# A change to a kernel

A Trainium2 kernel in Tile. Each change is traced through the code before it is run; then its result is given, and at the end why.

## The inputs

From the reference program:

~~~python
D_MODEL = 2048
BATCH = 1
SEQ = 256
DEPTH = 1
NSA_HEADS = 8
NSA_KV_HEADS = 2
NSA_GROUP = NSA_HEADS // NSA_KV_HEADS
HEAD_DIM = 128
NSA_DIM = NSA_HEADS * HEAD_DIM
NSA_KV_DIM = NSA_KV_HEADS * HEAD_DIM
CMP_BLOCK = 32
CMP_STRIDE = 16
SEL_BLOCK = 64
SEL_TOPK = 16
WINDOW = 512
WIN_Q_BLOCK = 128
SEL_Q_BLOCK = 64
ROPE_THETA = 10000.0
FORCE_SCORE = 1e9
DN_HEADS = 8
DN_HEAD_DIM = 128
DN_DIM = DN_HEADS * DN_HEAD_DIM
DN_CHUNK = 64
CONV_K = 4
D_FF = -(-(8 * D_MODEL) // (3 * 256)) * 256
NORM_EPS = 1e-6
NEG_INF = -1e30
IN_SPLITS = (NSA_DIM, 6 * NSA_KV_DIM, 3 * NSA_HEADS, 3 * DN_DIM, DN_DIM, DN_HEADS, DN_HEADS, 2 * D_MODEL)
N_IN = sum(IN_SPLITS)
kernel_name = 'hybrid_nsa_gdn_block'
_drawn_inputs = setup_inputs
def setup_inputs(seed: int = 0) -> dict:
    key = jax.random.key(seed)
    ks = jax.random.split(key, 24)
    def nrm(k, shape, fan_in):
        return jax.random.normal(k, shape, jnp.float32) * fan_in ** -0.5
    def gain(k, shape):
        return 1.0 + 0.02 * jax.random.normal(k, shape, jnp.float32)
    dt = jnp.exp(jax.random.uniform(ks[5], (DEPTH, DN_HEADS), jnp.float32, math.log(1e-3), math.log(1e-1)))
    return {
        'x': jax.random.normal(ks[0], (BATCH, SEQ, D_MODEL), jnp.float32),
        'norm1_w': gain(ks[1], (DEPTH, D_MODEL)),
        'w_in': nrm(ks[2], (DEPTH, D_MODEL, N_IN), D_MODEL),
        'conv_w': nrm(ks[3], (DEPTH, CONV_K, 1, 3 * DN_DIM), CONV_K),
        'a_log': jnp.log(jax.random.uniform(ks[4], (DEPTH, DN_HEADS), jnp.float32, 1.0, 16.0)),
        'dt_bias': dt + jnp.log(-jnp.expm1(-dt)),
        'dn_norm_w': gain(ks[6], (DEPTH, DN_HEAD_DIM)),
        'cmp_pe_k': 0.02 * jax.random.normal(ks[7], (DEPTH, CMP_BLOCK, HEAD_DIM), jnp.float32),
        'cmp_w1_k': nrm(ks[8], (DEPTH, CMP_BLOCK * HEAD_DIM, HEAD_DIM), CMP_BLOCK * HEAD_DIM),
        'cmp_w2_k': nrm(ks[9], (DEPTH, HEAD_DIM, HEAD_DIM), HEAD_DIM),
        'cmp_pe_v': 0.02 * jax.random.normal(ks[10], (DEPTH, CMP_BLOCK, HEAD_DIM), jnp.float32),
        'cmp_w1_v': nrm(ks[11], (DEPTH, CMP_BLOCK * HEAD_DIM, HEAD_DIM), CMP_BLOCK * HEAD_DIM),
        'cmp_w2_v': nrm(ks[12], (DEPTH, HEAD_DIM, HEAD_DIM), HEAD_DIM),
        'w_up_nsa': nrm(ks[13], (DEPTH, NSA_DIM, D_MODEL), NSA_DIM),
        'w_up_dn': nrm(ks[14], (DEPTH, DN_DIM, D_MODEL), DN_DIM),
        'w_o': nrm(ks[15], (DEPTH, D_MODEL, D_MODEL), D_MODEL),
        'norm2_w': gain(ks[16], (DEPTH, D_MODEL)),
        'w_ffn_gate': nrm(ks[17], (DEPTH, D_MODEL, D_FF), D_MODEL),
        'w_ffn_up': nrm(ks[18], (DEPTH, D_MODEL, D_FF), D_MODEL),
        'w_ffn_down': nrm(ks[19], (DEPTH, D_FF, D_MODEL), D_FF),
        'norm_f_w': gain(ks[20], (D_MODEL,)),
    }
def setup_inputs(seed=0):
    import zlib
    import numpy as np
    out = dict(_drawn_inputs(seed))
    spreads = {}
    factors = {'norm1_w': 4.38,
     'dn_norm_w': 8.0,
     'cmp_pe_k': 64.0,
     'cmp_pe_v': 64.0,
     'norm2_w': 13.811,
     'norm_f_w': 8.253}
    for name, (base, spread) in spreads.items():
        noise = np.random.default_rng([zlib.crc32(name.encode()), seed]).standard_normal(out[name].shape)
        drawn = base * np.exp(spread * noise) if base else spread * noise
        out[name] = __import__('jax').numpy.asarray(drawn.astype(out[name].dtype))
    for name, factor in factors.items():
        out[name] = (out[name] * factor).astype(out[name].dtype)
    return out
~~~

## The kernel

This version passes the check below. Parts that the changes do not touch are left out, as marked.

~~~python
import math
from contextlib import ExitStack
import concourse.bass as bass
import concourse.tile as tile
from concourse import mybir
F32 = mybir.dt.float32
F32R = mybir.dt.float32r
I32 = mybir.dt.int32
AF = mybir.ActivationFunctionType
OP = mybir.AluOpType
AX = mybir.AxisListType
P = 128
# ... lines 13 to 15 left out
DFF = 5632
NFG = DFF // 512
SEVEN = (18, 19, 20, 21, 10, 11, 12, 13, 14, 15, 16, 17)
LONE = (2, 4, 6, 8, 10)
WO7 = (0, 2, 4, 6)
EPS = 1e-6
ZW = 4288
XW = (4144, 4112, ZW)
# ... lines 24 to 29 stand in the diff
          ("dnw", 128), ("alog", 8), ("dtb", 8)]
def offsets(table):
    o, d = 0, {}
    for n, w in table:
        d[n] = (o, w)
        o += w
    return d, o
class Arena:
# ... lines 38 to 46 left out
    def alloc(self, shape, segs="m", p=P):
        n = math.prod(shape)
        n = (n + 7) // 8 * 8
        for s in segs:
# ... lines 51 to 53 left out
            for i, (o, m) in enumerate(free):
# ... lines 55 to 58 left out
class Buf:
# ... lines 60 to 68 left out
    def free(self):
        f = self.arena.segs[self.seg][1]
        f.append((self.o, self.n))
# ... lines 72 to 78 left out
class Kern:
# ... lines 80 to 84 left out
    def nm(self, s):
        self.uid += 1
        return f"{s}{self.uid}"
    def add(self, gen, lane=0):
        self.lanes[lane].append(gen)
    def pump(self):
        self.pumps += 1
        for q in self.lanes:
            while q:
                try:
                    next(q[0])
                    break
                except StopIteration:
                    q.pop(0)
    def drain(self):
        while any(self.lanes):
# ... lines 101 to 131 stand in the diff
        hi = self.wp.tile([P, 1024], F32R, tag="hi", bufs=self.NH, name=self.nm("hi"))
        lo = self.wp.tile([P, 1088], F32R, tag="lo", bufs=self.NH, name=self.nm("lo"))
        hv = hi[:, :m * w].rearrange("p (k n) -> p k n", n=w)
        lv = lo[:, o:o + m * w].rearrange("p (k n) -> p k n", n=w)
        with self.tc.high_priority(offset=self.HP):
            nc.scalar.activation(hv, v, AF.Copy)
            nc.vector.tensor_tensor(lv, v, hv.bitcast(F32), op=OP.subtract)
        return hv, lv
    def group(self, srcs, acts, w=512, t_outer=False):
        if t_outer:
            ps = [self.aux("mm")[:], self.aux("mm")[:]]
        else:
            bank = self.pmain.tile([P, 2, 512], F32, tag="mm", name=self.nm("mm"))
            ps = [bank[:, t, :] for t in range(2)]
        n = len(srcs)
        tail = []
        for c, src in enumerate(srcs):
            rv = self.load(src, w)
            for h in range(2):
                hv, lv = self.split(rv[h], w)
                parts = []
                for k in range(2):
                    i = c * 4 + h * 2 + k
                    parts.append((w, acts(i), hv, lv, k, i == 0, i == 4 * n - 1))
                if t_outer and 2 * c + h >= 2 * n - 3:
                    tail += parts
                else:
                    for part in parts:
                        for t in range(2):
                            self.nat_mm(ps[t], t, *part)
                self.pump()
        for t in range(2):
            for part in tail:
                self.nat_mm(ps[t], t, *part)
        return ps
# ... lines 167 to 190 stand in the diff
        for ps in self.chunks_t(srcs, acts):
            pass
        if out is None:
            return ps
        self.nc.scalar.activation(out, ps, AF.Copy)
        return out
    def chunks_t(self, srcs, acts):
        nc = self.nc
        ps = self.pmain.tile([P, 2, 512], F32, tag="mm", name=self.nm("mm"))[:, :, 0:256]
        n = len(srcs)
        for c, src in enumerate(srcs):
            rv = self.load(src, 256, nk=8)
            for h in range(2):
                hv, lv = self.split(rv[h], 256, 16 * self.nudge)
                self.nudge = False
                for p in range(3):
                    for k in range(4):
                        a = acts(c * 8 + h * 4 + k)
                        for f in range(2):
                            nc.tensor.matmul(ps[:, f], (hv, hv, lv)[p][:, k, f * P:f * P + P], a[:, p % 2, :],
                                             start=c + h + p + k == 0, stop=c == n - 1 and h + p + k == 6,
                                             skip_group_check=True)
                self.pump()
            yield ps
# ... lines 215 to 220 left out
    def hilo2(self, hi, lo, v):
        self.pin(self.nc.scalar.activation(hi, v, AF.Copy))
        self.nc.vector.tensor_tensor(lo, v, hi.bitcast(F32), op=OP.subtract)
    def nat_mm(self, ps, t, w, a, hv, lv, k, begin, last):
        nc = self.nc
        o = ps[:, :w]
        sl = slice(t * P, (t + 1) * P)
        nc.tensor.matmul(o, a[:, 0, sl], hv[:, k, :], start=begin, stop=False)
        nc.tensor.matmul(o, a[:, 0, sl], lv[:, k, :], start=False, stop=False)
        nc.tensor.matmul(o, a[:, 1, sl], hv[:, k, :], start=False, stop=last)
    def small(self, shape, name, dt=F32, bufs=None):
        kw = {} if bufs is None else dict(tag=name, bufs=bufs)
        tl = self.sp.tile([P] + list(shape), dt, name=self.nm(name), **kw)
        return tl
    def rsqrt(self, v, shape, tag):
# ... lines 236 to 239 left out
        for _ in range(3):
# ... lines 241 to 244 left out
    def pin(self, ins):
        return self.tc.keep_in_program_order(ins)
    def aux(self, name="aux"):
        return self.paux.tile([P, 512], F32, tag="aux", bufs=3, name=self.nm(name))
# ... lines 249 to 254 left out
    def dn_small(self, ab):
        nc, V = self.nc, self.nc.vector
# ... lines 257 to 259 left out
        T = lambda n: self.small(sh, n)
        x, ax, e, den, s, z, q, r, g = [T("dn" + c) for c in "xaedszqrg"]
        eb = T("eb")
        nc.scalar.activation(eb[:], b, AF.Exp, scale=-1.0)
        V.tensor_scalar(eb[:], eb[:], 1.0, None, op0=OP.add)
        self.beta = T("beta")
# ... lines 266 to 270 left out
        nc.scalar.activation(e[:], ax[:], AF.Exp, scale=-1.0)
# ... lines 272 to 283 left out
        for _ in range(7):
# ... lines 285 to 287 left out
        self.gc = T("gc")
        self.egc = T("egc")
# ... lines 290 to 301 left out
        self.brk = T("brk")
        yield
        for _ in range(3):
# ... lines 305 to 313 left out
        for _ in range(6):
            yield
        order = [(t, hg) for t in range(2) for hg in range(2)]
        for i in range(len(order) + 1):
            if i < len(order):
# ... lines 319 to 321 left out
                if t == 0:
                    self.pin(V.tensor_tensor(self.kd[:, hs], E[:, :, 127], self.gc[:, 0, hs], op=OP.subtract))
                for j in range(4):
                    h = hg * 4 + j
                    self.pin(V.tensor_scalar(E[:, j, :], E[:, j, :], self.gc[:, t, h:h + 1], 0.0, op0=OP.subtract, op1=OP.min))
# ... lines 327 to 335 left out
        V = self.nc.vector
# ... lines 337 to 341 left out
    def conv_taps(self, pre, cT, feat0):
        nc, V = self.nc, self.nc.vector
        cw = self.sm["cw"]
        for f in range(4):
            o = (feat0 + f) * 4
            self.pin(nc.scalar.activation(cT[:, f, :], pre[:, f, 0:256], AF.Copy, scale=cw[:, o:o + 1]))
# ... lines 348 to 355 left out
    def prep_k(self, pre, cT, hg):
        nc, V = self.nc, self.nc.vector
# ... lines 358 to 361 left out
        for t in range(2):
# ... lines 363 to 366 left out
            sq = self.ar.alloc([4, 128], "zyxm")
            nc.scalar.activation(sq.ap, bv, AF.Square)
            V.tensor_reduce(ss[:, t, :], sq.ap, axis=AX.X, op=OP.add)
            sq.free()
            banks.append(bv)
# ... lines 372 to 385 left out
        for _ in range(3):
# ... lines 387 to 400 left out
        nc, V = self.nc, self.nc.vector
# ... lines 402 to 446 left out
        for _ in range(2):
# ... lines 448 to 455 left out
        for _ in range(6):
            yield
    def prep_v(self, pre, cT, hg):
        nc, V = self.nc, self.nc.vector
        yield from self.conv_taps(pre, cT, 16 + hg * 4)
        for _ in range(2):
# ... lines 462 to 472 left out
    def prep_q(self, pre, cT, hg):
        nc, V = self.nc, self.nc.vector
# ... lines 475 to 478 left out
        for t in range(2):
# ... lines 480 to 483 left out
            sq = self.ar.alloc([4, 128], "zyxm")
# ... lines 485 to 491 left out
        for _ in range(3):
# ... lines 493 to 502 left out
        for _ in range(2):
            yield
    def dn_main(self):
        nc, V = self.nc, self.nc.vector
# ... lines 507 to 621 left out
    def dn_norm(self, o, t, hg):
        nc, V = self.nc, self.nc.vector
        hs = slice(hg * 4, hg * 4 + 4)
        sq = self.ar.alloc([4, 128], "xwm")
# ... lines 626 to 638 left out
        nc, V = self.nc, self.nc.vector
# ... lines 640 to 649 left out
        nc.scalar.activation(oh, bv, AF.Copy, scale=self.dnwc[:])
        V.scalar_tensor_tensor(ol, bv, self.dnwc[:], oh.bitcast(F32), op0=OP.mult, op1=OP.subtract)
        o.free()
    def rope(self, x):
        V = self.nc.vector
        t = self.ar.alloc([2, 256], "my")
        lo, hi = slice(0, 64), slice(64, 128)
        c, s = (self.cs[n].unsqueeze(1).to_broadcast([P, 2, 256]) for n in ("rc", "rs"))
        self.pin(V.tensor_tensor(t[lo], x[hi], s[hi], op=OP.mult))
        self.pin(V.tensor_tensor(t[hi], x[lo], s[lo], op=OP.mult))
        yield
        self.pin(V.tensor_tensor(x.ap, x.ap, c, op=OP.mult))
        self.pin(V.tensor_tensor(x.ap, x.ap, t.ap, op=OP.add))
        t.free()
        yield
    def nsa_kv(self):
        nc, V = self.nc, self.nc.vector
# ... lines 667 to 675 left out
        for kind, n in ((0, "pek"), (1, "pev")):
            nc.scalar.activation(KH[:, kind, 1024:1056], self.sm[n], AF.Copy)
            V.tensor_tensor(KH[:, kind, 1056:1088], self.sm[n], KH[:, kind, 1024:1056].bitcast(F32), op=OP.subtract)
# ... lines 679 to 681 left out
        for x in (kc, ks, kw):
            for i, _ in enumerate(self.rope(x)):
# ... lines 684 to 697 left out
        for kind in range(2):
            bank = self.paux.tile([P, 512], F32, tag="acc", bufs=1, name=self.nm("hid"))
            for u in range(2):
                rv = self.load(self.t["w1"][kind * 2 + u], 512)
                for h in range(2):
                    hv, lv = self.split(rv[h], 512)
                    for k in range(2):
                        for q in range(2):
# ... lines 706 to 708 left out
                            nc.tensor.matmul(bank[:68, :256], lhs, hv[:, k, cs], start=p == 0, stop=False)
                            nc.tensor.matmul(bank[:68, :256], lhs, lv[:, k, cs], start=False, stop=p == 15)
                    for _ in range(3):
# ... lines 712 to 725 left out
            nc.scalar.activation(y[:], y[:], AF.Tanh, scale=math.sqrt(2.0 / math.pi))
# ... lines 727 to 731 left out
            if kind == 0:
                nc.tensor.matmul(bank[:, :30], self.sm["w2k"], y[:], start=True, stop=True)
                bv = bank[:, :30].rearrange("p (h c) -> p h c", h=2)
                hi, lo = zk[:, 0, :, 256:271], zk[:, 1, :, 256:271]
                nc.scalar.activation(hi, bv, AF.Copy)
                V.tensor_tensor(lo, bv, hi.bitcast(F32), op=OP.subtract)
            else:
# ... lines 739 to 745 left out
                nc.scalar.activation(vcs[0:15], bank[:15, :256], AF.Copy)
                nc.scalar.activation(vcs[64:79], bank[:15, :256], AF.Copy)
                V.tensor_tensor(vcs[32:47], bank[:15, :256], vcs[0:15].bitcast(F32), op=OP.subtract)
    def nsa_q(self):
        nc, V = self.nc, self.nc.vector
        ar = self.ar
        sg, zk = self.gat, self.zk
        self.pin(nc.scalar.activation(sg[:], sg[:], AF.Exp, scale=-1.0))
# ... lines 754 to 762 left out
        for i, x in enumerate(self.qT4):
# ... lines 764 to 775 left out
        def scores(t, h):
            kvh, nk, j = h // 4, P * (t + 1), h % 4
# ... lines 778 to 780 left out
            s = ar.alloc([2, nk])
# ... lines 782 to 795 left out
            V.tensor_reduce(mx[:], s.ap, axis=AX.X, op=OP.max)
            V.tensor_scalar(mx[:], mx[:], -SCALE, None, op0=OP.mult)
            for br in range(2):
                nc.scalar.activation(s[:, br, :], s[:, br, :], AF.Exp, scale=SCALE, bias=mx[:, br:br + 1], accum_out=sm[:, br:br + 1])
# ... lines 800 to 804 left out
        def cmp_softmax(t, kvh):
# ... lines 806 to 808 left out
            V.tensor_reduce(mx[:], sv, axis=AX.X, op=OP.max)
            V.tensor_tensor(sv, sv, self.bc(mx[:], 15), op=OP.subtract)
            nc.scalar.activation(sv, sv, AF.Exp, scale=SCALE)
            V.tensor_reduce(mx[:], sv, axis=AX.X, op=OP.add)
# ... lines 813 to 816 left out
            hi = pw[:, :, 0:64].rearrange("p j (a n) -> p j a n", a=2)[:, :, :, 0:15]
            nc.scalar.activation(hi, sv.unsqueeze(2).to_broadcast([P, 4, 2, 15]), AF.Copy)
            V.tensor_tensor(pw[:, :, 64:79], sv, pw[:, :, 0:15].bitcast(F32), op=OP.subtract)
# ... lines 820 to 826 left out
        def transp(t, h, s):
# ... lines 828 to 834 left out
            nc.scalar.activation(pt.ap, bv[:, 0:2 * nb, :], AF.Copy)
            s.free()
            return pt
        def values(t, h, pt):
            kvh, nb, j = h // 4, t + 1, h % 4
            if j == 0:
                self.ob = self.paux.tile([P, 512], F32, tag="acc", bufs=1, name=self.nm("oacc"))
# ... lines 842 to 848 left out
        def cmp_values(t, kvh):
# ... lines 850 to 856 left out
            nc.scalar.activation(oh, ov, AF.Copy)
            V.tensor_tensor(ol, ov, oh.bitcast(F32), op=OP.subtract)
        heads = [(t, h) for t in range(2) for h in range(8)]
        ss, pts = {}, {}
        for i in range(len(heads) + 5):
# ... lines 862 to 880 left out
            for _ in range(2):
# ... lines 882 to 884 left out
    def build(self):
        ctx, tc, nc, t = self.ctx, self.tc, self.nc, self.t
        V = nc.vector
        self.NH = 3
        self.nudge = False
        self.HP = 600
        self.wp = ctx.enter_context(tc.tile_pool(name="wp", bufs=3))
# ... lines 892 to 896 left out
        self.pmain = ctx.enter_context(tc.tile_pool(name="pmain", bufs=2, space=bass.MemoryType.PSUM))
        self.paux = ctx.enter_context(tc.tile_pool(name="paux", bufs=1, space=bass.MemoryType.PSUM))
        co, cn = offsets(CONSTS)
        so, sn = offsets(SMALLS)
        kept = self.cp.tile([P, 128], F32, name="ident"), self.cp.tile([P, 16], F32, name="n2t")
        loads = []
        self.ones = self.cp.tile([P, 8], F32, name="ones")
        nc.gpsimd.memset(self.ones[:], 1.0)
# ... lines 905 to 913 stand in the diff
        ap_ = actx.enter_context(tc.tile_pool(name="arena", bufs=1))
        self.ar = Arena()
        main = ap_.tile([P, MAIN], F32, name="main")
        views = []
        for n, (table, total), keep in (("consts", (co, cn), kept[0]), ("smalls", (so, sn), kept[1])):
            k = keep.shape[1]
            rest = ap_.tile([P, total - k], F32, name=n)
            loads += [(keep[:], t[n][:, 0:k]), (rest[:], t[n][:, k:])]
            views.append({m: rest[:, o - k:o - k + w] if o else keep[:] for m, (o, w) in table.items()})
# ... lines 923 to 930 left out
        self.ar.add("z", zs_, ZW)
        self.ar.add("w", ws_, 4096)
        self.dn_done = False
        self.odn = self.onsa = None
        self.kT, self.kdn, self.vb, self.qT, self.attnT = {}, {}, {}, {}, {}
        self.cq = self.small([2, 8], "cq")
        xT = self.ar.alloc([16, 256], "x")
        sq = self.ar.alloc([4, 4, 256], "y")
# ... lines 939 to 953 stand in the diff
                        kt = 4 * c + k
                        nw = n1[:, kt:kt + 1]
# ... lines 956 to 962 stand in the diff
            V.tensor_scalar(v[:], ss, 1.0 / D, EPS, op0=OP.mult, op1=OP.add)
            r = self.rsqrt(v[:], [2], name)
            return r
        def row_bcast(r, name):
            bank = self.aux(name)
            for tt in range(2):
                self.pin(nc.tensor.matmul(bank[:, tt * P:(tt + 1) * P], r[:, tt:tt + 1].to_broadcast([P, P]), self.cs["ident"], start=True, stop=True))
# ... lines 970 to 976 left out
        def evac_zab(g, ps):
            w = ZAB_W[g]
            o = 40 if g == 0 else 0
            z0 = sum(ZAB_W[:g]) + o - 40
            for tt in range(2):
                if g == 0:
                    V.tensor_scalar(ab[:, tt, :], ps[tt][:, 0:16], rstd1[:, tt:tt + 1], None, op0=OP.mult)
# ... lines 984 to 998 stand in the diff
            bank = self.aux("ssx")
            for tt in range(2):
                self.pin(nc.tensor.matmul(bank[:, tt:tt + 1], s1[:, tt * P:(tt + 1) * P], self.ones[:, 0:1], start=True, stop=True))
            v = norm_factor(bank[:, 0:2], "r1")
            V.tensor_copy(rstd1[:], v[:])
            xT.free()
            sq.free()
            evac_zab(0, ps[0])
            yield
            evac_zab(1, ps[1])
# ... lines 1009 to 1013 left out
        ps = self.pair(zab[:2], hact, ZAB_W, first)
        self.add(rms1(ps))
        ps = self.group(zab[2], hact, ZAB_W[2])
        evac_zab(2, ps)
# ... lines 1018 to 1038 left out
        unitsw = [([wo(n, g, c) for c in range(2)], scrW[n, i]) for n in range(2) for i, g in enumerate(WO7)]
        def differ(b):
            self.pin(V.tensor_tensor(b[:, 0], b[:, 2], b[:, 0], op=OP.subtract))
            self.pin(V.tensor_tensor(b[:, 2], b[:, 3], b[:, 2], op=OP.subtract))
            yield
            self.pin(V.tensor_tensor(b[:, 3], b[:, 3], b[:, 0], op=OP.subtract))
            self.pin(V.tensor_tensor(b[:, 1], b[:, 1], b[:, 3], op=OP.subtract))
            yield
        def ahead(rounds, segs):
            for begin, units in rounds:
                while self.pumps < begin:
                    yield
                bufs = self.ar.alloc([len(units), 4, 512], segs)
                for j, (srcs, _) in enumerate(units):
                    for c in range(2):
                        self.pin(nc.scalar.dma_start(bufs[:, j, 2 * c:2 * c + 2], srcs[c]))
                    yield
                    yield
                for _ in range(2):
                    yield
                for j in range(len(units)):
                    yield from differ(bufs[:, j])
                for j, (_, dst) in enumerate(units):
                    yield
                    self.pin(nc.scalar.dma_start(dst, bufs[:, j]))
                for _ in range(3):
                    yield
                bufs.free()
        self.add(ahead([(112, unitsw[1:3]), (131, unitsw[4:6])], "m"), 3)
        self.add(ahead([(101, unitsw[0:1]), (112, unitsw[3:4])], "w"), 4)
        self.kvT = [nsaT(g) for g in range(4)]
        self.add(self.nsa_kv(), 1)
        ps = self.group([t["nsav"][c] for c in range(4)], hact)
        self.vn = [self.ar.alloc([512]) for _ in range(2)]
        for tt in range(2):
            nc.scalar.activation(self.vn[tt].ap, ps[tt], AF.Copy, scale=rstd1[:, tt:tt + 1])
# ... lines 1075 to 1078 left out
        for g in range(16):
# ... lines 1080 to 1082 left out
            mg.append(m)
        self.drain()
        v7 = lambda w: w.rearrange("p (m n) -> p m n", n=P)
        temp = lambda n: pb.tile([P, 512], F32, tag="tmp", bufs=4, name=self.nm(n))[:]
        def sums(blk, s):
            a11, a21, a12, a22 = blk
            V.tensor_tensor(s[0], a21, a22, op=OP.add)
            V.tensor_tensor(s[2], a11, a21, op=OP.subtract)
            V.tensor_tensor(s[1], s[0], a11, op=OP.subtract)
            V.tensor_tensor(s[3], a12, s[1], op=OP.subtract)
        def parts(hi, lo, v):
            nc.scalar.activation(hi, v, AF.Copy)
            V.tensor_tensor(lo, v, hi.bitcast(F32), op=OP.subtract)
        def blocks(hi, lo):
            return [hi[:, m] for m in range(7)], [lo[:, m] for m in range(7)]
        def one_left(v, cuts, s=None):
# ... lines 1099 to 1102 left out
            (hi, lo), put = cuts
            put(hi, lo, 0, 2, z1[:, :, 0])
            put(hi, lo, 2, 3, z1[:, 1, 1].unsqueeze(1))
            yield
            put(hi, lo, 3, 7, s)
            yield
        def put(hi, lo, m0, m1, v):
            parts(hi[:, m0:m1], lo[:, m0:m1], v)
        def staged(b, units, lead):
            for _ in range(lead):
                yield
            for srcs, dst in units:
                for c in range(2):
                    self.pin(nc.scalar.dma_start(b[:, 2 * c:2 * c + 2], srcs[c]))
                for _ in range(6):
# ... lines 1118 to 1121 left out
                for _ in range(3):
# ... lines 1123 to 1127 left out
        def halved(v, own=None, keep=lambda i: i):
            m = v.shape[1]
            if own is not None:
                hi, lo = own[:, 0:1024], own[:, 1024:2048]
            else:
                hi = self.wp.tile([P, 1024], F32R, tag="hi", bufs=self.NH, name=self.nm("hi"))
                lo = self.wp.tile([P, 1088], F32R, tag="lo", bufs=self.NH, name=self.nm("lo"))
            hv = hi[:, :m * 512].rearrange("p (k n) -> p k n", n=512)
            lv = lo[:, :m * 512].rearrange("p (k n) -> p k n", n=512)
            with tc.high_priority(offset=self.HP):
                keep(nc.scalar.activation(hv, v, AF.Copy))
                keep(V.tensor_tensor(lv, v, hv.bitcast(F32), op=OP.subtract))
            return hv, lv
        def chunk(*srcs):
            rv = self.raw()[:].rearrange("p (k n) -> p k n", n=512)
            k = 0
            for src in srcs:
                m = src.shape[1]
                nc.sync.dma_start(rv[:, k:k + m], src)
                k += m
            return rv[:, 0:k]
        def banks(acc, prod):
            begun = set()
            def products(*items, last=()):
                hv, lv = items[0][3]
                for bank, ahi, alo, _, k in items:
                    nc.tensor.matmul(bank, ahi, hv[:, k, :], start=id(bank) not in begun, stop=False)
                    nc.tensor.matmul(bank, alo, hv[:, k, :], start=False, stop=False)
                    begun.add(id(bank))
                for i, (bank, ahi, _, _, k) in enumerate(items):
                    end = any(b is bank for b in last) and all(it[0] is not bank for it in items[i + 1:])
                    nc.tensor.matmul(bank, ahi, lv[:, k, :], start=False, stop=end)
# ... lines 1160 to 1162 left out
            def seven(src, scr, factors, end, wide):
                p1, p5, p6, p7 = prod
                hi, lo = factors
                F = lambda bank, m, w, k: (bank, hi[m], lo[m], w, k)
                w = halved(chunk(src[0]))
                products(F(p1, 0, w, 0), F(acc[0], 1, w, 1), last=(p1,) if end else ())
                self.pump()
                yield
                w = halved(chunk(src[1][:, 1:2], scr[:, 1:2]))
                products(F(acc[1], 6, w, 0), F(acc[2], 2, w, 1))
                self.pump()
# ... lines 1174 to 1177 left out
                def whole():
                    w = halved(chunk(scr[:, 0:4:2]))
                    products(F(p5, 3, w, 0), F(p7, 5, w, 1), last=(p5, p7) if end else ())
                    self.pump()
                for part in (whole, short) if wide else (short, whole):
                    part()
                    yield
            return four, seven
        def early(prod, ys):
            p1, p5, p6, p7 = prod
            u, v, w = temp("u"), temp("v"), temp("w")
            nc.scalar.activation(u, p1, AF.Copy)
# ... lines 1190 to 1222 left out
        def merged(g):
# ... lines 1224 to 1228 left out
            for _ in one_left(v.rearrange("p a b -> p (a b)"), (leftw[WO7.index(g)], put), s.ap):
# ... lines 1230 to 1241 left out
        pb = ctx.enter_context(tc.tile_pool(name="pb", bufs=1, reuse_waits="tile"))
# ... lines 1243 to 1248 left out
        hh = self.four(pb, "h2", "h2", 48, 48)
# ... lines 1250 to 1272 left out
        def later(n, *steps):
            for wait, c in steps:
                for _ in range(wait):
# ... lines 1276 to 1424 left out
        def lefts():
# ... lines 1426 to 1449 left out
            hi, zl, yr = v7(ct_[:, 7168:8064]), v7(z2[:, 3584:4224]), v7(yl[:, 3584:3840])
            left[11] = [hi[:, m] for m in range(7)], [zl[:, m] for m in range(5)] + [yr[:, m] for m in range(2)]
            def put9(hi, lo, m0, m1, v):
                for a, b in ((m0, min(m1, 5)), (max(m0, 5), m1)):
                    if a < b:
                        parts(hi[:, a:b], zl[:, a:b] if b <= 5 else yr[:, a - 5:b - 5], v[:, a - m0:b - m0])
            yield from one_left(own[2], ((hi, None), put9))
# ... lines 1457 to 1460 left out
        def scaled(tt, q, eng, by, weighted=True):
# ... lines 1462 to 1464 left out
            elif eng is nc.scalar:
                self.pin(nc.scalar.activation(y, y, AF.Copy, scale=rf[tt][:]))
# ... lines 1467 to 1469 left out
        b1 = self.pmain.tile([P, 2, 512], F32, tag="mm", name=self.nm("mm"))
        one = [b1[:, 0, :], b1[:, 1, :], self.aux("mm")[:], self.aux("mm")[:]]
        b2 = self.pmain.tile([P, 2, 512], F32, tag="mm", name=self.nm("mm"))
        two = [b2[:, 0, :], b2[:, 1, :], self.aux("mm")[:], self.paux.tile([P, 512], F32, tag="acc", bufs=1, name="mmx")[:]]
        self.add(lefts())
        for p in range(2):
            acc, prod = (one, two) if p == 0 else (two, one)
            def last_half(q, w):
                a, sl = fa[q // 2], slice(P, 2 * P)
                hv, lv = w
                for j, bank in enumerate((acc[3], prod[0])):
                    o, cs = bank[:, 256 * j:256 * j + 256], slice(256 * j, 256 * j + 256)
                    for k in range(2):
                        kk = q % 2 * 2 + k
                        nc.tensor.matmul(o, a[:, 0, kk, sl], hv[:, k, cs], start=j == 1 and k == 0, stop=False)
                        nc.tensor.matmul(o, a[:, 0, kk, sl], lv[:, k, cs], start=False, stop=False)
                        nc.tensor.matmul(o, a[:, 1, kk, sl], hv[:, k, cs], start=False, stop=k == 1)
# ... lines 1487 to 1491 left out
            def plain_unit(q):
                for c in range(2):
                    src = chunk(wd(p, plain[q], c))
                    four_of(q, c, halved(src), last=q == NP - 1)
                    if q or c:
                        self.pump()
# ... lines 1498 to 1522 left out
            def weigh_wf():
                for c in range(2):
                    g = 2 * p + c
                    nc.scalar.activation(wf[g], wf[g], AF.Copy, scale=-0.5)
            if p == 0:
# ... lines 1528 to 1535 left out
                for tt in range(2):
                    for c in range(2):
                        y = ys[2 * tt + c]
                        sv, part = sst[:, tt:tt + 1], ssf[:, tt, c:c + 1]
                        V.tensor_tensor(y, acc[2 * tt + c], y, op=OP.add)
                        nc.scalar.activation(junk, y, AF.Square, scale=D ** -0.5, accum_out=part)
                        V.tensor_scalar(sv, part, sv if c else EPS, None, op0=OP.add)
                ys0 = ys
                def weighted():
                    for _ in range(6):
# ... lines 1546 to 1563 left out
            pin(nc.scalar.activation(u, p1, AF.Copy))
# ... lines 1565 to 1580 left out
            def square(i, g, cols=slice(0, 512)):
                part = ssf[:, i // 2, g:g + 1]
                pin(nc.scalar.activation(junk[:, cols], ys[i][:, cols], AF.Square, scale=D ** -0.5, accum_out=part))
                return part
            def more(tt, part):
                sv = sst[:, tt:tt + 1]
                pin(V.tensor_scalar(sv, part, sv, None, op0=OP.add))
            def factor(tt, part):
                sv = sst[:, tt:tt + 1]
                root = self.small([1], f"root{tt}")
                pin(nc.scalar.activation(root[:], part, AF.Sqrt, bias=sv))
                rf[tt] = r = self.small([1], f"rf{tt}")
                more(tt, part)
# ... lines 1594 to 1610 left out
            part = square(0, 0)
            more(0, part)
            part = square(1, 1)
            pin(V.tensor_tensor(ys[3], u, ys[3], op=OP.add))
            pin(V.tensor_tensor(ys[2], u, ys[2], op=OP.add))
            factor(0, part)
# ... lines 1617 to 1623 left out
            part = square(3, 0, a)
# ... lines 1625 to 1627 left out
            more(1, part)
            part = square(3, 1, b)
            factor(1, part)
# ... lines 1631 to 1634 left out
def host_consts(np):
    f = np.float32
    i = np.arange(P)
    ident = np.eye(P, dtype=f)
    utri = (i[:, None] <= i[None, :]).astype(f)
    offmask = (i[:, None] // 32 < i[None, :] // 32).astype(f)
    cm = np.where(i[None, :] <= i[:, None], 0.0, NEG).astype(f)
    sel = np.zeros((P, 2, 2, 15), f)
# ... lines 1643 to 1648 left out
    sel = sel.reshape(P, 60)
    tok = i[:, None, None] + P * np.arange(2)[None, :, None]
    end = np.arange(15)[None, None, :] * 16 + 31
    cmpm = np.where(end <= tok, 0.0, NEG).astype(f).reshape(P, 30)
    anyv = (tok[:, :, 0] >= 31).astype(f)
    inv = f(1.0) / (10000.0 ** (np.arange(0, P, 2) / P)).astype(f)
    ang = (np.arange(S, dtype=f)[:, None] * inv[None, :]).astype(f)
    cos, sin = np.cos(ang).astype(f), np.sin(ang).astype(f)
    rc = np.concatenate([cos, cos], axis=1).T
    rs = np.concatenate([sin, -sin], axis=1).T
    d = dict(ident=ident, utri=utri, offmask=offmask, cm=cm, sel=sel, cmpm=cmpm, anyv=anyv, rc=rc, rs=rs)
    return np.ascontiguousarray(np.concatenate([d[n] for n, _ in CONSTS], axis=1))
def pack(inp):
    import numpy as np
    C = np.ascontiguousarray
    def tiles(w, width):
        K, N = w.shape
        n, nk = N // width, 8 if width == 256 else 4
        c = K // (nk * P)
        return C(w.reshape(c, nk, P, n, width).transpose(3, 0, 2, 1, 4)).reshape(n * c, P, nk, width)
    x = np.asarray(inp["x"])[0]
    w = np.asarray(inp["w_in"])[0]
    g = lambda n: np.asarray(inp[n])[0]
    out = {}
    out["xT"] = C(x.T.reshape(16, P, S).transpose(1, 0, 2))
    out["x"] = C(x.reshape(2, P, D).transpose(1, 0, 2))
    zab = np.concatenate([w[:, 6680:6696], w[:, 2560:2584], w[:, 5656:6680]], axis=1)
    c0 = 0
    for i, n in enumerate(ZAB_W):
        out[f"zab{i}"] = tiles(zab[:, c0:c0 + n], n)
        c0 += n
    out["wdn"] = tiles(np.concatenate([w[:, 3608:5656], w[:, 2584:3608]], axis=1), 256)
    kv = [w[:, 1024 + 256 * i:1280 + 256 * i] for i in range(6)]
    out["nsa"] = tiles(np.concatenate([kv[0], kv[1], kv[2], kv[4], w[:, 0:1024]], axis=1), 256)
    out["nsav"] = tiles(np.concatenate([kv[3], kv[5]], axis=1), 512)
    out["wmg"] = tiles(np.concatenate([w[:, 8744:10792], w[:, 6696:8744]], axis=1), 256)
# ... lines 1685 to 1687 left out
    fg = tiles(g("w_ffn_gate"), 256).reshape(2 * NFG, 1, 2, P, 8, 256)
    fu = tiles(g("w_ffn_up"), 256).reshape(2 * NFG, 1, 2, P, 8, 256)
    out["wfg"] = np.concatenate([fg, fu], axis=1).reshape(NFG * 8, P, 8, 256)
    out["wd"] = tiles(g("w_ffn_down"), 512)
    w1 = [g("cmp_w1_k"), g("cmp_w1_v")]
    out["w1"] = C(np.stack([a.reshape(2, 2, 8, P, P).transpose(1, 3, 2, 0, 4) for a in w1]).reshape(4, P, 4, 512))
    rep = lambda v: np.broadcast_to(v[None, :], (P, v.shape[0]))
    d = dict(
        cw=g("conv_w")[:, 0, :].reshape(4, 24, P).transpose(2, 1, 0).reshape(P, 96),
# ... lines 1697 to 1703 stand in the diff
    return out
def kernel(**inputs):
    import numpy as np
    import concourse.bacc as bacc
    from concourse.bass_utils import run_bass_kernel_spmd
    nc = bacc.Bacc("TRN2", target_bir_lowering=False, num_devices=1)
    arrays, aps = {}, {}
    for name, a in pack(inputs).items():
# ... lines 1712 to 1717 left out
    return r.results[0]["out_y"].reshape(1, S, D)
~~~

## The check

Each version is built for the chip and then run in the instruction-level simulator with its race detector on. The run must end, and the outputs must be finite and agree with the reference within bounds. A version can fail by a data race, a semaphore race, a deadlock, NaN or inf, wrong values, a read of memory that it has not written, or a refusal by the build. The simulator fills memory that was never written with NaN and refuses most reads of bytes that still belong to an earlier tile. Tile gives a tile its slot at its first write; tiles of one tag take their slots in the order in which the code first writes them, while other ready work may be reordered; a deadlock over slots is found when the kernel is built. The race detector takes semaphore waits and drains, with what follows from them, as order. Queue order serves between TensorE's matmuls and transposes, except in the row-tile case below; on another engine it does not order a compute instruction's write after an earlier compute instruction's read, whatever the distance. It also counts as data races, when nothing orders them, two engines on one PSUM bank and 32-partition quadrant, reads included; two matmuls from different row tiles of one tiling mode into one bank and quadrant; and two Pool instructions in which different Q7 cores both read or both write the same 16 partitions, the cores being counted from each operand's start partition. A wait on an engine's compute instruction covers its earlier compute instructions. Most reads of SBUF or PSUM bytes last written under another tensor's name are refused, padding included.

## Change 1, to the kernel above

~~~diff
--- before.py
+++ after.py
@@ -24,6 +24,7 @@
 NEG = -1e30
 SCALE = 128 ** -0.5
 ZAB_W = [354, 354, 356]
+LEAD = 272 + ZAB_W[0] + ZAB_W[1]
 CONSTS = [("ident", 128), ("utri", 128), ("offmask", 128), ("cm", 128), ("sel", 60), ("cmpm", 30),
           ("anyv", 2), ("rc", 256), ("rs", 256)]
 SMALLS = [("n2", 16), ("cw", 96), ("pek", 32), ("pev", 32), ("w2k", 128), ("w2v", 128),
@@ -101,31 +102,49 @@
             self.pump()
     def raw(self):
         return self.wp.tile([P, 1024], F32, tag="raw", bufs=6, name=self.nm("raw"))
-    def load(self, src, w, nk=4, parts=None):
+    def load(self, src, w, nk=4):
         nc = self.nc
         m = nk // 2
         rv = [self.raw()[:, :m * w].rearrange("p (k n) -> p k n", n=w) for _ in range(2)]
-        if parts:
-            for i, (k0, k1) in enumerate(parts):
-                self.on_load(k0, k1)
-                h = k0 // m
-                (nc.scalar if i < 2 else nc.sync).dma_start(rv[h][:, k0 - m * h:k1 - m * h, :], src[:, k0:k1, :])
-        else:
-            for h in range(2):
-                nc.sync.dma_start(rv[h], src[:, m * h:m * h + m, :])
+        for h in range(2):
+            nc.sync.dma_start(rv[h], src[:, m * h:m * h + m, :])
         return rv
-    def split_one(self, rv, w, h, ahead):
-        nc = self.nc
-        hi = self.wp.tile([P, 1024], F32R, tag="hi", bufs=self.NH, name=self.nm("hi"))
-        lo = self.wp.tile([P, 1088], F32R, tag="lo", bufs=self.NH, name=self.nm("lo"))
-        hv = hi[:, :2 * w].rearrange("p (k n) -> p k n", n=w)
-        lv = lo[:, :2 * w].rearrange("p (k n) -> p k n", n=w)
-        with self.tc.high_priority(offset=self.HP):
-            for k in range(2):
-                self.pin(nc.scalar.activation(hv[:, k, :], rv[h][:, k, :], AF.Copy))
-                ahead(2 * h + k)
-                self.pin(nc.vector.tensor_tensor(lv[:, k, :], rv[h][:, k, :], hv[:, k, :].bitcast(F32), op=OP.subtract))
-        return hv, lv
+    def lead(self, first, ps, ws, acts):
+        nc, src, n1, prep = self.nc, first.src, first.n1, first.prep0
+        at = (0, 16, 272, 272 + ws[0], LEAD)
+        raws = []
+        for k in range(4):
+            r = self.raw()
+            for o, e in ((0, at[3]), (at[3], LEAD)) if k == 0 else ((16, LEAD),):
+                nc.sync.dma_start(r[:, o:e], src[k][:, o:e])
+            raws.append(r)
+        first.load(1)
+        halves = {}
+        for k in range(4):
+            r = raws[k]
+            n, x = r[:, 0:16] if k == 0 else n1[:], r[:, 16:272]
+            if k % 2 == 0:
+                for g in range(2):
+                    halves[g] = [self.wp.tile([P, c], F32R, tag=v, bufs=self.NH, name=self.nm(v))[:, :2 * ws[g]].rearrange("p (k n) -> p k n", n=ws[g])
+                                 for v, c in (("hi", 1024), ("lo", 1088))]
+            with self.tc.high_priority(offset=self.HP):
+                if k:
+                    prep(k, n, x)
+                for g in range(2):
+                    w = r[:, at[2 + g]:at[3 + g]]
+                    hi, lo = (v[:, k % 2] for v in halves[g])
+                    self.pin(nc.scalar.activation(hi, w, AF.Copy))
+                    if k == 0 and g == 0:
+                        prep(k, n, x)
+                        self.pin(nc.scalar.activation(n1[:], n, AF.Copy))
+                    self.pin(nc.vector.tensor_tensor(lo, w, hi.bitcast(F32), op=OP.subtract))
+            a = acts(k)
+            for g in range(2):
+                for p in range(3):
+                    for t in range(2):
+                        nc.tensor.matmul(ps[g][t][:, :ws[g]], a[:, p == 1, t * P:(t + 1) * P], halves[g][p // 2][:, k % 2], start=k + p == 0, stop=False)
+                if k % 2:
+                    self.pump()
     def split(self, v, w, o=0):
         nc = self.nc
         m = v.shape[1]
@@ -167,24 +186,22 @@
     def pair(self, srcs, acts, ws, first):
         bank = self.pmain.tile([P, 2, 512], F32, tag="mm", name=self.nm("mm"))
         ps = [[self.aux("mm")[:], self.aux("mm")[:]], [bank[:, t, :] for t in range(2)]]
+        self.lead(first, ps, ws, acts)
         n = len(srcs[0])
-        for c in range(n):
+        for c in range(1, n):
             for g in range(2):
-                w, lead = ws[g], c == 0 and g == 0
-                rv = self.load(srcs[g][c], w, parts=[(0, 1), (1, 2), (2, 4)] if lead else None)
-                if g == (c == 0) and c + 1 < n:
+                w = ws[g]
+                rv = self.load(srcs[g][c], w)
+                if g and c + 1 < n:
                     first.load(c + 1)
                 for h in range(2):
-                    if lead:
-                        hv, lv = self.split_one(rv, w, h, first.prep0)
-                    else:
-                        if g == 0:
-                            first.prep(c, h)
-                        hv, lv = self.split(rv[h], w)
+                    if g == 0:
+                        first.prep(c, h)
+                    hv, lv = self.split(rv[h], w)
                     for k in range(2):
                         i = c * 4 + h * 2 + k
                         for t in range(2):
-                            self.nat_mm(ps[g][t], t, w, acts(i), hv, lv, k, i == 0, i == 4 * n - 1)
+                            self.nat_mm(ps[g][t], t, w, acts(i), hv, lv, k, False, i == 4 * n - 1)
                     self.pump()
         return ps
     def group_t(self, srcs, acts, out=None):
@@ -905,9 +922,8 @@
         warm = self.cp.tile([P, 8], F32, name="warm")
         nc.scalar.activation(warm[:], self.ones[:], AF.Copy)
         n1 = self.cp.tile([P, 16], F32, name="n1t")
-        nc.sync.dma_start(n1[:], t["n1"])
         idle = self.aux("idle")
-        for _ in range(9):
+        for _ in range(7):
             self.pin(nc.tensor.matmul(idle[:, :128], self.ones[:, 0:1].to_broadcast([P, P]), self.ones[:, 1:2].to_broadcast([P, P]), start=True, stop=True))
         actx = ExitStack()
         MAIN = 12288
@@ -939,15 +955,16 @@
         self.cp.tile([P, 72], F32, name="pad")
         hh = self.four(self.hp, "a", "hh", 16, 0)
         class First:
+            src = t["lead"]
             def load(_, c):
-                if c:
-                    nc.sync.dma_start(xT[:, 4 * c:4 * c + 4, :], t["xT"][:, 4 * c:4 * c + 4, :])
-            def part(_, k0, k1):
-                nc.sync.dma_start(xT[:, k0:k1, :], t["xT"][:, k0:k1, :])
-            def prep0(_, k):
-                nw, hi, lo = n1[:, k:k + 1], hh[0][:, 0, k, :], hh[0][:, 1, k, :]
-                self.pin(V.tensor_scalar(hi, xT[:, k, :], nw, None, op0=OP.mult))
-                self.pin(V.scalar_tensor_tensor(lo, xT[:, k, :], nw, hi.bitcast(F32), op0=OP.mult, op1=OP.subtract))
+                nc.sync.dma_start(xT[:, 4 * c:4 * c + 4, :], t["xT"][:, 4 * c:4 * c + 4, :])
+            def prep0(_, k, n, x):
+                nw, hi, lo = n[:, k:k + 1], hh[0][:, 0, k, :], hh[0][:, 1, k, :]
+                if k:
+                    self.pin(nc.scalar.activation(hi, x, AF.Copy, scale=nw))
+                else:
+                    self.pin(V.tensor_scalar(hi, x, nw, None, op0=OP.mult))
+                self.pin(V.scalar_tensor_tensor(lo, x, nw, hi.bitcast(F32), op0=OP.mult, op1=OP.subtract))
             def prep(_, c, h):
                 with tc.high_priority(offset=self.HP):
                     for k in (2 * h, 2 * h + 1):
@@ -956,7 +973,7 @@
                         nc.scalar.activation(hh[c][:, 0, k, :], xT[:, kt, :], AF.Copy, scale=nw)
                         V.scalar_tensor_tensor(hh[c][:, 1, k, :], xT[:, kt, :], nw, hh[c][:, 0, k, :].bitcast(F32), op0=OP.mult, op1=OP.subtract)
         first = First()
-        self.on_load = first.part
+        first.n1 = n1
         hact = lambda k: hh[k // 4][:, :, k % 4, :]
         def norm_factor(ss, name):
             v = self.small([2], name + "v")
@@ -984,15 +1001,17 @@
                     V.tensor_scalar(self.gat[:, tt, :], ps[tt][:, 16:40], rstd1[:, tt:tt + 1], None, op0=OP.mult)
                 nc.scalar.activation(self.zs[:, tt, z0:z0 + w - o], ps[tt][:, o:w], AF.Silu, scale=rstd1[:, tt:tt + 1])
         def squares():
-            for c in range(4):
-                for _ in range(3):
+            for i, wait in enumerate((3, 4, 4, 3)):
+                for _ in range(wait):
                     yield
-                if c == 2:
+                if i == 2:
+                    first.load(0)
                     for dst, src in loads:
                         self.pin(nc.sync.dma_start(dst, src))
-                self.pin(nc.scalar.activation(sq[:, c], xT[:, 4 * c:4 * c + 4, :], AF.Square))
-                if c:
-                    V.tensor_tensor(sq[:, 0], sq[:, 0], sq[:, c], op=OP.add)
+                c = (i + 1) % 4
+                self.pin(nc.scalar.activation(sq[:, i], xT[:, 4 * c:4 * c + 4, :], AF.Square))
+                if i:
+                    V.tensor_tensor(sq[:, 0], sq[:, 0], sq[:, i], op=OP.add)
         def rms1(ps):
             s1 = sq[:, 1, 0, :]
             V.tensor_reduce(s1, sq[:, 0].rearrange("p k n -> p n k"), axis=AX.X, op=OP.add)
@@ -1697,7 +1716,8 @@
         n2=g("norm2_w").reshape(16, P).T,
         pek=g("cmp_pe_k").T, pev=g("cmp_pe_v").T, w2k=g("cmp_w2_k"), w2v=g("cmp_w2_v"),
         dnw=rep(g("dn_norm_w")), alog=rep(g("a_log")), dtb=rep(g("dt_bias")))
-    out["n1"] = C(g("norm1_w").reshape(16, P).T)
+    n1 = g("norm1_w").reshape(16, P).T
+    out["lead"] = C(np.stack([np.concatenate([n1, out["xT"][:, k], out["zab0"][0][:, k], out["zab1"][0][:, k]], axis=1) for k in range(4)]))
     out["smalls"] = C(np.concatenate([d[n] for n, _ in SMALLS], axis=1))
     out["consts"] = host_consts(np)
     out["wf"] = C(rep(np.asarray(inp["norm_f_w"])))
~~~

### Trace

1. The hunks, in order.
- `LEAD = 272 + 354 + 354 = 980`, a new constant.
- `load` loses `parts`; `split_one` goes; `lead` is new. It uses four `raw` tiles (bufs 6), tags `hi` and `lo` (bufs 3), `n1`, `hh[0]`, and PSUM `ps[0]` (two `aux` tiles) and `ps[1]` (one `mm` tile, two banks).
- `pair` calls `lead`, loops c from 1, and passes `begin=False`.
- The DMA into `n1` is removed; idle matmuls go from 9 to 7.
- `First` gains `src = t["lead"]`; `load` is unconditional; `part` goes; `prep0` takes `n` and `x`, with ScalarE writing `hi` for k > 0.
- `first.n1 = n1` replaces `on_load`.
- `squares` waits 3, 4, 4, 3 pumps, squares chunks 1, 2, 3, 0, and loads chunk 0 at i == 2.
- The host packs `lead` of shape [4, 128, 980] in place of `n1`.

2. Layout. `at = (0, 16, 272, 626, 980)`. The host concatenates 16, 256, 354 and 354 columns, so the offsets match, and 980 fits the 1024-column `raw` tile. `zab0[0][:, k]` is k-tile k of chunk 0, shape [128, 354]. For k = 0 the DMAs cover 0:626 and 626:980; for k = 1 to 3 they cover 16:980. Columns 0:16 are read only under `if k == 0`, so the unwritten columns of the later tiles are never read. The two DMAs of k = 0 write disjoint columns.

3. Who writes `n1`? `nc.scalar.activation(n1[:], n, AF.Copy)` at k = 0, g = 0, fp32 SBUF to fp32 SBUF on ScalarE. The first reads are `prep(1, n1[:], x)`, traced later, and `n1[:, kt:kt + 1]` in `prep`. The neighbour on ScalarE, `activation(hi, x, AF.Copy, scale=nw)`, reads it as a pointer on the same engine. The Trainium skill, "VectorE: DVE Perf Modes", warns that a same-engine read after write can be stale without a semaphore, measured also for a ScalarE accumulator output used as the next op's scale operand. The code sits in ordinary Tile context, which tracks the read after write and emits the wait. At k = 0 `prep0` takes `r[:, 0:16]` directly, column 0, landed by the first DMA.

4. Slots of `raw`. `lead` takes slots 0 to 3. At c = 1, g = 0 takes slots 4 and 5; g = 1 needs two slots released by `raws[0]` and `raws[1]`. Their readers are the ScalarE and VectorE instructions of k = 0 and 1, which depend on their own DMAs, the first `hi`/`lo` slots, `hh[0]` and the `n1` written at k = 0, and on nothing later. `first.load(1)` is issued before that blocking load. No cycle forms here.

5. Slots of `hi` and `lo`, three each. k = 0 makes A (g = 0) and B (g = 1); k = 2 makes C and D. First writes run A, B, C, D. D needs a slot freed by A, whose last readers are the k = 1, g = 0 matmuls. These need `hh[0]` k = 1 and A's second half, all written at k = 1, earlier than D's write on ScalarE and VectorE. On TensorE the matmuls that read D are traced after them. Is D's write placed before an instruction A still needs? The pinned order puts k = 1 before k = 2, so no. At c = 1 the next tile needs B's slot, freed by the k = 1, g = 1 matmuls, again earlier.

6. The three products. p = 0: `a[:, False]` with `halves[g][0]`, hi times hi. p = 1: `a[:, True]` with `halves[g][0]`, activation lo times weight hi. p = 2: `a[:, False]` with `halves[g][1]`, hi times weight lo. These are the three terms of `nat_mm`. The index `p == 1` is a Python bool, a subclass of int with values 0 and 1. Does the access-pattern indexing accept it? The Trainium skill does not say, and the indexing code is not printed; read as an integer it gives the [128, 128] slice needed. This stays an open build risk.

7. Accumulation flags. `start=k + p == 0` is true once for each (g, t). The four outputs lie in four separate banks: two `aux` tiles, and `bank[:, t, :]` of 512 fp32 each. The Trainium skill, "PSUM — Partial Sum Buffer", states that the first flag clears written-bits of only the bank holding the output, so the interleaved groups do not disturb each other. All later matmuls add, and `i == 4 * n - 1` (15, with n = 4) ends each group at c = 3. `aux` has three slots: `idle` and two accumulators. The width is 354, within one bank.

8. Pump counts. `lead` pumps at k = 1 and k = 3 for each g, four pumps, equal to the four of the old c = 0. The total in `pair` stays 16, so the thresholds of `ahead` are unmoved. The line that adds `squares` is left out; it stands before `pair` if it is to be pumped there. The old body ran at pumps 4, 7, 10, 13. The new body runs at pumps 4, 8, 12, 15.

9. Each square against its load. Pump 4 squares chunk 1; `first.load(1)` is traced inside `lead` before any pump. At c = 1, g = 0 gives pumps 5 and 6; g = 1 traces `first.load(2)` and gives pumps 7 and 8, so pump 8 finds chunk 2 traced. At c = 2, g = 1 traces `first.load(3)` before pumps 11 and 12, and pump 12 squares chunk 3. The same trip calls `first.load(0)`, and pump 15 squares chunk 0. The waits of 4 even leave one pump spare. All sixteen k-tiles are summed into `sq[:, 0]`. The generator ends at pump 15, before `rms1` is added after pump 16 and frees `xT`.

10. `prep(c, h)` reads chunk c at g = 0 of trip c: chunk 1 loaded in `lead`, chunk 2 at c = 1, chunk 3 at c = 2. Each load precedes its use in trace order. `xT` chunk 0 is no longer read by `prep0`, only by the late square. The `loads` of constants move from pump 10 to pump 12; the printed users, `evac_zab` and `row_bcast`, come after `pair`.

11. Removed blocks. The two ScalarE-issued DMAs and `on_load` go together, with no manual waits attached. The inputs `zab0` and `zab1` still serve c = 1 to 3. The lines that declare DRAM tensors loop over `pack`, so `lead` is declared and `t["n1"]` has no printed user left. Operands are legal: ScalarE writing F32R `hi` with a pointer scale mirrors `prep`, and the DMAs are fp32 to fp32 on the sync queue. No on-chip tile is added.

12. Weighing. No certain fault was found. The riskiest new access is the write of D's `hi` and `lo` in a three-slot tag while A and B are live; it is closed by the k = 1 matmuls on `halves[g][p // 2][:, k % 2]`, which depend on nothing later. Next is the square of a freshly loaded chunk, closed by `if g and c + 1 < n: first.load(c + 1)`. The bool index remains a possible refusal at build. The forecast is a pass.

Verdict before the run: it passes the check (chance of passing: 80 in 100).

### Result

The version passed the check.

## Why change 1 passed

A near version read memory that it had not written, or went out of bounds:

~~~text
RuntimeError: Attempt to read data for sbuf tensor xs_99 (id: 14) accessed memory that's uninitialized
~~~

From that version to this one:

~~~diff
--- before.py
+++ after.py
@@ -1002,6 +1002,6 @@
                 nc.scalar.activation(self.zs[:, tt, z0:z0 + w - o], ps[tt][:, o:w], AF.Silu, scale=rstd1[:, tt:tt + 1])
         def squares():
-            for i in range(4):
-                for _ in range(3):
+            for i, wait in enumerate((3, 4, 4, 3)):
+                for _ in range(wait):
                     yield
                 if i == 2:
~~~

The weak place is `squares`, which is paced by pumps while `pair` traces the `xT` loads. The change makes trip i square chunk `c = (i + 1) % 4`, one chunk further ahead than before. The deciding rule comes from the code: a read traced before its load has no writer to wait on.

`lead` gives pumps 1 to 4. `if g and c + 1 < n: first.load(c + 1)` traces chunk 2 after pump 6 and chunk 3 after pump 10. With waits of 3 each, the bodies run at pumps 4, 7, 10 and 13. Pump 7 finds chunk 2, but pump 10 belongs to c = 2, g = 0, so `activation(sq[:, i], xT[:, 4 * c:4 * c + 4, :], AF.Square)` reads chunk 3 before its load. That fits "accessed memory that's uninitialized". The message names `xs_99`, likely the backing tile of arena segment "x" that holds `xT`; it does not name the instruction.

`enumerate((3, 4, 4, 3))` moves the bodies to pumps 4, 8, 12 and 15, each after its load; chunk 0 is loaded at pump 12 and squared at 15. The earlier kernel had the same waits of 3 but squared chunk c on trip c, reading chunk 3 only at pump 13, and it traced the load of chunk 3 at c = 2, g = 0, before pump 9. A chip run: not run.

The trace in hindsight. Step 9 decided it, on the right cause; pumps 4, 8, 12, 15 recount correctly. One detail of step 10 is false: the printed `evac_zab` reads none of the tiles that `loads` fills; of the two users named there, only `row_bcast` does, through `self.cs["ident"]`. Its "one pump spare" holds (chunk 2 is traced before pump 7, chunk 3 before pump 11), though it did not note that waits of 3 reach chunk 3 at pump 10. Step 12 ranked the `hi`/`lo` slots above this access; the near version failed here instead. Steps 8 and 9 assumed that `squares` is added just before `pair` with no earlier pump, steps 7 and 8 took n = 4, which fits `pack` (2048 rows in chunks of 512), and steps 10 and 11 rested on unseen users of `loads` and `t["n1"]`. The result settles the `p == 1` index (accepted by the build) and the slot cycles of steps 4 and 5.

To carry over. Where a generator paced by `pump` calls reads tiles that another loop loads, and a change alters which chunk each trip reads or where the loads are traced, number the pumps and confirm that each load is traced before the pump that reads it.
